# A change to a kernel

A Trainium2 kernel in raw Bass. Each change is traced through the code before it is run; then its result is given, and at the end why.

## The inputs

From the reference program:

~~~python
D_MODEL = 1024
BATCH = 1
SEQ = 2048
DEPTH = 1
DEC_BATCH = 8
DEC_SEQ = 4
PAST_LEN = 16384
PAGE_SIZE = 128
D_MIX = D_MODEL
CONV_CH = D_MIX // 2
CONV_WIDTH = 31
CONV_GROUPS = 4
MLSTM_HEADS = 4
MLSTM_WIDTH = D_MIX - CONV_CH
MLSTM_HEAD_DIM = MLSTM_WIDTH // MLSTM_HEADS
MLSTM_CHUNK = 64
D_FF = ((8 * D_MODEL // 3 + 127) // 128) * 128
FFN_CONV_WIDTH = 3
PLE_DIM = 256
EPS = 1e-6
OFF_Q = 2 * CONV_CH
OFF_K = OFF_Q + MLSTM_WIDTH
OFF_V = OFF_K + MLSTM_WIDTH
OFF_O = OFF_V + MLSTM_WIDTH
OFF_I = OFF_O + MLSTM_WIDTH
OFF_F = OFF_I + MLSTM_HEADS
IN_COLS = OFF_F + MLSTM_HEADS
kernel_name = "hymba_conformer_mlstm_convffn_step"
_drawn_inputs = setup_inputs
def setup_inputs(seed: int = 0) -> dict:
    key = jax.random.key(seed)
    ks = jax.random.split(key, 32)
    nrm = jax.random.normal
    f32 = jnp.float32
    def gain(kk, n):
        return 1.0 + 0.05 * nrm(kk, (DEPTH, n), f32)
    return {
        "x_prompt": nrm(ks[0], (BATCH, SEQ, D_MODEL), f32),
        "x_sample": nrm(ks[1], (DEC_BATCH, DEC_SEQ, D_MODEL), f32),
        "p_prompt": nrm(ks[2], (DEPTH, BATCH, SEQ, PLE_DIM), f32),
        "p_sample": nrm(ks[3], (DEPTH, DEC_BATCH, DEC_SEQ, PLE_DIM), f32),
        "state_conv_mix": 0.5 * nrm(ks[4], (DEPTH, DEC_BATCH, CONV_WIDTH - 1, CONV_CH), f32),
        "state_mlstm_C": 0.3 * nrm(ks[5], (DEPTH, DEC_BATCH, MLSTM_HEADS, MLSTM_HEAD_DIM, MLSTM_HEAD_DIM), f32),
        "state_mlstm_n": 0.5 * jnp.abs(nrm(ks[6], (DEPTH, DEC_BATCH, MLSTM_HEADS, MLSTM_HEAD_DIM), f32)),
        "state_mlstm_m": nrm(ks[7], (DEPTH, DEC_BATCH, MLSTM_HEADS), f32),
        "state_conv_ffn": nrm(ks[8], (DEPTH, DEC_BATCH, FFN_CONV_WIDTH - 1, 2 * D_FF), f32),
        "g_mix_pre": gain(ks[9], D_MODEL),
        "w_in": nrm(ks[10], (DEPTH, D_MODEL, IN_COLS), f32) * D_MODEL ** -0.5,
        "b_igate": 0.1 * nrm(ks[11], (DEPTH, MLSTM_HEADS), f32),
        "b_fgate": 3.0 + 0.5 * nrm(ks[12], (DEPTH, MLSTM_HEADS), f32),
        "w_conv_mix": nrm(ks[13], (DEPTH, CONV_WIDTH, CONV_CH), f32) * CONV_WIDTH ** -0.5,
        "b_conv_mix": 0.02 * nrm(ks[14], (DEPTH, CONV_CH), f32),
        "g_conv_norm": gain(ks[15], CONV_CH),
        "b_conv_norm": 0.02 * nrm(ks[16], (DEPTH, CONV_CH), f32),
        "g_mlstm_norm": gain(ks[17], MLSTM_WIDTH),
        "w_out": nrm(ks[18], (DEPTH, D_MIX, D_MODEL), f32) * D_MIX ** -0.5,
        "g_mix_post": gain(ks[19], D_MODEL),
        "g_ffn_pre": gain(ks[20], D_MODEL),
        "w_up": nrm(ks[21], (DEPTH, D_MODEL, 2 * D_FF), f32) * D_MODEL ** -0.5,
        "w_conv_ffn": nrm(ks[22], (DEPTH, FFN_CONV_WIDTH, 2 * D_FF), f32) * FFN_CONV_WIDTH ** -0.5,
        "b_conv_ffn": 0.02 * nrm(ks[23], (DEPTH, 2 * D_FF), f32),
        "w_down": nrm(ks[24], (DEPTH, D_FF, D_MODEL), f32) * D_FF ** -0.5,
        "g_ffn_post": gain(ks[25], D_MODEL),
        "g_ple": gain(ks[26], D_MODEL),
        "w_ple": nrm(ks[27], (DEPTH, PLE_DIM, D_MODEL), f32) * PLE_DIM ** -0.5,
        "w_ple_gate": nrm(ks[28], (DEPTH, D_MODEL, D_MODEL), f32) * D_MODEL ** -0.5,
    }
def setup_inputs(seed=0):
    import zlib
    import numpy as np
    out = dict(_drawn_inputs(seed))
    spreads = {}
    factors = {'b_conv_mix': 2.679, 'b_conv_norm': 4.698, 'b_conv_ffn': 3.649, 'g_ple': 23.189}
    for name, (base, spread) in spreads.items():
        noise = np.random.default_rng([zlib.crc32(name.encode()), seed]).standard_normal(out[name].shape)
        drawn = base * np.exp(spread * noise) if base else spread * noise
        out[name] = jnp.asarray(drawn.astype(out[name].dtype))
    for name, factor in factors.items():
        out[name] = (out[name] * factor).astype(out[name].dtype)
    return out
~~~

## The kernel

This version passes the check below. Parts that the changes do not touch are left out, as marked.

~~~python
from contextlib import ExitStack
import numpy as np
import concourse.bass as bass
from concourse import mybir
ALU = mybir.AluOpType
ACT = mybir.ActivationFunctionType
F32 = mybir.dt.float32
F32R = mybir.dt.float32r
BF16 = mybir.dt.bfloat16
P = 128
D = 1024
KD = D // P
SEQ, DEC_B, DEC_S = 2048, 8, 4
SAMP = DEC_B * DEC_S
TOK = SEQ + SAMP
NBLK = 5
T = TOK // NBLK
TP = T - SAMP
NCH = 4
GATES = 36
LC = T // NCH
LL = TP // NCH
CW = 31
CT = 4
H = 4
DF = 2816
FT = DF // P
FH = FT // 2
PLE = 2
EPS = 1e-6
E1 = P + 1
GROUPS = 108
UNITS = 108
FRONT = 12
EARLY = 8
LATE = FRONT - EARLY
# ... lines 37 to 44 stand in the diff
        self.g_dna = self.g_upa + 2 * FH
        self.g_upb = self.g_dna + KD
        self.g_dnb = self.g_upb + 2 * FH
        self.g_next = self.g_dnb + KD
        self.g_fin = self.g_next + (0 if last else LATE)
        self.u_dna = self.g_upa + 2 * FH
        self.u_upb = self.u_dna + FH
        self.u_dnb = self.u_upb + 2 * FH
        self.u_next = self.u_dnb + FH
        self.u_fin = self.u_next + (0 if last else LATE)
AT = {last: Places(last) for last in (False, True)}
def blocks_of(g, last):
    at = AT[last]
    if g < at.g_dna:
        return [(g, k) for k in range(KD)]
    if g < at.g_upb:
        return [(at.u_dna + n // 8, n % 8) for n in range((g - at.g_dna) * FH, (g - at.g_dna + 1) * FH)]
    if g < at.g_dnb:
        return [(at.u_upb + g - at.g_upb, k) for k in range(KD)]
    if g < at.g_next:
        return [(at.u_dnb + n // 8, n % 8) for n in range((g - at.g_dnb) * FH, (g - at.g_dnb + 1) * FH)]
# ... lines 66 to 75 stand in the diff
USED_UP = {last: used_up(last) for last in (False, True)}
def product_order(last):
    out = []
    for g in range(FRONT, AT[last].g_fin + len(FIN)):
        n = len(blocks_of(g, last))
        if g in (AT[last].g_dna, AT[last].g_dnb):
            out += [(g, k) for k in range(n - 1)] + [(g + 1, k) for k in range(n - 1)]
            out += [(g, n - 1), (g + 1, n - 1)]
        elif g not in (AT[last].g_dna + 1, AT[last].g_dnb + 1):
            out += [(g, k) for k in range(n)]
    return out
def unit_ends(last):
# ... lines 88 to 90 left out
    parts = [(u, at) for u, at in ends.items() if at[1] != len(blocks_of(at[0], last)) - 1]
    return ends, {u: i for i, (u, _) in enumerate(parts)}, {at: u for u, at in parts}
UNIT_ENDS = {last: unit_ends(last) for last in (False, True)}
PARTS = len(UNIT_ENDS[False][1])
SPLITS = UNITS
W_EARLY, W_LATE, W_FIN = 86, 94, 98
SPLIT_UNITS = [u for u in range(FRONT + UNITS)
               if not G_EARLY <= u < G_EARLY + EARLY and not AT[False].u_next <= u < AT[False].u_fin]
SPLIT_NTH = {u: r for r, u in enumerate(SPLIT_UNITS)}
# ... lines 100 to 117 stand in the diff
    u = row - W_EARLY
    return u % RING, sum(v % RING == u % RING for v in range(u + 1))
VEC = {}
_at = 0
for _name, _n in (("g_mix_pre", 8), ("g_mix_post", 8), ("g_ffn_pre", 8), ("g_ffn_post", 8), ("g_ple", 8),
                  ("b_conv_mix", 4), ("g_conv_norm", 4), ("b_conv_norm", 4), ("g_mlstm_norm", 4),
                  ("b_conv_ffn", 2 * FT), ("w_conv_mix", CT * CW), ("w_conv_ffn", 3 * 2 * FT)):
    VEC[_name] = _at
# ... lines 126 to 132 stand in the diff
class Signal:
    def __init__(self, sem, per, ring=0, unit=1):
        self.sem, self.per, self.ring, self.unit = sem, per, ring, unit
    def done(self, blk, k):
        return blk * (self.per * self.unit) + (self.ring + k) * self.unit
    def free(self, blk, j):
        return blk * (self.per * self.unit) + (j + 1) * self.unit
def hymba_layer(nc, t):
    ctx = ExitStack()
    with ctx:
        def sb(name, shape, dt=F32):
            return ctx.enter_context(nc.sbuf_tensor(name, shape, dt))
# ... lines 145 to 156 left out
        mix_room = sb("mix_room", [P, 2970])
# ... lines 158 to 161 left out
        cv = sb("cv", [P, CT, T])
# ... lines 163 to 169 left out
        ident = sb("ident", [P, P])
# ... lines 171 to 179 left out
        q_dec = out_room[:, 5 * (E1 + P):5 * (E1 + P) + DEC_B * SAMP]
        mixf = out_room[:, 4 * T:8 * T].rearrange("p (c t) -> p c t", c=4)
        conv_tok = f_room[:, 16 * T:16 * T + CT * 4 * P].rearrange("p (c n e) -> p c n e", c=CT, e=P)
        wv_dec_a = f_room[:, 14 * T:14 * T + 6 * E1].rearrange("p (b e) -> p b e", e=E1)
        wv_dec_b = mix_room[:, 1680 + DEC_B * E1:1680 + (DEC_B + 2) * E1].rearrange("p (b e) -> p b e", e=E1)
        sq = temp_room[:, 0:4 * T].rearrange("p (r t) -> p r t", r=4)
        hf = temp_room[:, 4 * T:8 * T].rearrange("p (r t) -> p r t", r=4)
        h_tok = temp_room[:, 0:H * 5 * E1].rearrange("p (h c e) -> p h c e", h=H, e=E1)
        wexp = temp_room[:, H * 5 * E1:H * 5 * E1 + T]
        ext = temp_room[:, 0:4 * 434].rearrange("p (r s t) -> p r s t", r=2, s=2)
        wv = mix_room[:, 0:4 * E1].rearrange("p (c e) -> p c e", e=E1)
        c_st = mix_room[:, 516:516 + 4 * E1].rearrange("p (c e) -> p c e", e=E1)
# ... lines 192 to 198 stand in the diff
        p_raw = qkv_tiles[:, 0:2, :]
        x_next_a = rows[:, 0:4, :]
        x_next_b = qkv_tiles[:, 2:6, :]
        glu_v = mix_room[:, 0:2 * T].rearrange("p (r t) -> p r t", r=2)
        glu_s = mix_room[:, 2 * T:4 * T].rearrange("p (r t) -> p r t", r=2)
# ... lines 204 to 225 left out
        m0, m1, m2, m3, m4, m5 = (ctx.enter_context(nc.psum_tensor(f"m{i}", [P, 512], F32)) for i in range(6))
# ... lines 227 to 240 left out
        s_evac = signal("s_evac", GROUPS, ring=2)
# ... lines 242 to 251 left out
        s_xres = signal("s_xres", 16)
        s_gluuse = signal("s_gluuse", 4, ring=2)
        s_conv = signal("s_conv", 4)
        s_t1 = signal("s_t1", 4)
        s_ctok = signal("s_ctok", 4)
        s_lnvar = signal("s_lnvar", 3)
        s_lnstd = signal("s_lnstd", 3)
        s_ln = signal("s_ln", 8)
        s_t2 = signal("s_t2", 8)
        s_mixf = signal("s_mixf", 8)
# ... lines 262 to 292 left out
        s_phi = signal("s_phi", 1)
        s_plo = signal("s_plo", 1)
        s_ple = signal("s_ple", 8)
        s_fgate = signal("s_fgate", 8)
        s_fin = signal("s_fin", 8)
# ... lines 298 to 305 left out
        def _(sp):
# ... lines 307 to 358 left out
            sp.wait_ge(s_fin.sem, s_fin.done(NBLK - 1, KD))
# ... lines 360 to 365 left out
            sp.wait_ge(s_yout.sem, s_yout.done(NBLK - 1, 1))
            sp.wait_ge(s_cout.sem, 16 * H)
        @block.gpsimd
        def _(pool):
            def low_part(n, r):
                slot = split_at(r) % RING
                pool.wait_ge(s_hi.sem, n + 1)
                nc.gpsimd.tensor_tensor(w[:, slot, 1, :], w_raw[:, r % RAW, :], w[:, slot, 0, :].bitcast(F32),
                                        ALU.subtract).then_inc(s_w[slot].sem, 16)
# ... lines 375 to 384 left out
        def _(pe):
# ... lines 386 to 392 left out
            def group(blk, last, g, act, ready=None, part=None, then=None):
                    blocks = blocks_of(g, last)
                    if part is None or part[0] == 0:
                        pe.wait_ge(s_evac.sem, s_evac.free(blk, g))
                    seen = None if part is None or part[0] == 0 else blocks[part[0] - 1][0]
                    for n in range(*(part or (0, len(blocks)))):
                        u, b = blocks[n]
                        if u != seen:
                            pe.wait_ge(s_w[u % RING].sem, s_w[u % RING].done(blk, u // RING + 1))
                            seen = u
                        if ready:
                            ready(n)
                        cols = slice(b * P, b * P + P)
                        ins = split_product(proj[g % 2][:, 0:T], w[:, u % RING, 0, cols], w[:, u % RING, 1, cols],
                                            act[:, n, 0, :], act[:, n, 1, :], n == 0, n == len(blocks) - 1)
                        if (g, n) in UNIT_ENDS[last][2]:
                            ins.then_inc(s_part.sem, 1)
                        if n == len(blocks) - 1:
                            ins.then_inc(s_proj.sem, 1)
                        elif not last and g == G_EARLY + EARLY - 1:
                            ins.then_inc(s_hread.sem, 1)
                        if then and n in then:
                            then[n]()
            def norm_total(blk, n, sums=m4):
                pe.wait_ge(s_squse.sem, s_squse.done(blk, 8 * n + 8))
                for c in range(NCH):
                    ins = mm(sums[0:LC, c:c + 1], sq_sum[:, c * LC:(c + 1) * LC], ones[:, 0:1], start=(c == 0),
                             stop=True, skip_group_check=True)
                ins.then_inc(s_total.sem, 1)
            def norm_spread(blk, n, bank=m3):
                    pe.wait_ge(s_rstd.sem, s_rstd.done(blk, n + 1))
                    for c in range(NCH):
                        ins = nc.tensor.transpose(bank[:, c * LC:(c + 1) * LC], rstd[0:LC, c:c + 1].to_broadcast((LC, P)),
                                                  ident[0:LC, 0:LC])
                    ins.then_inc(s_rb.sem, 1)
# ... lines 428 to 435 left out
            def two_groups(blk, last, g, act, ready):
                for n in range(KD):
                    group(blk, last, g, act, ready, (n, n + 1))
                    group(blk, last, g + 1, act, None, (n, n + 1))
            norm_total(0, 0, sums=m5)
            norm_spread(0, 0, bank=m2)
            for i in range(FRONT):
                group(0, False, i, h, (lambda n: pe.wait_ge(s_h.sem, s_h.done(0, n + 1))) if i == 0 else None)
            gates()
            def program(blk, last):
                L = LL if last else LC
                def wait_h(m):
                    return lambda n: pe.wait_ge(s_h.sem, s_h.done(blk, 8 * m + n + 1))
                def row_columns():
                    pe.wait_ge(s_row.sem, s_row.done(blk, 1))
                    for c in range(NCH):
                        ins = nc.tensor.transpose(m0[0:L, c * 96:(c + 1) * 96], stack[0:96, c * L:(c + 1) * L],
                                                  ident[0:96, 0:96])
# ... lines 454 to 483 stand in the diff
                        pe.wait_ge(s_cuse.sem, s_cuse.done(blk, i))
                        if last:
                            pe.wait_ge(s_cnew.sem, i)
                    else:
                        pe.wait_ge(s_col.sem, s_col.done(blk, 1))
                    mm(m0[:, 0:T], sel[:, i, :], row_u, start=True, stop=False)
                    mm(m0[:, 0:T], ident_b[:, :], mask_b[:, int(last), :], start=False, stop=True)
                    pe.wait_ge(s_evac.sem, s_evac.done(blk, 12 + 3 * i + 3))
                    for c in range(NCH):
                        at = slice(c * L, (c + 1) * L)
                        ins = mm(m1[0:L, at], k[:, at], q[:, at], start=True, stop=True)
                    if last:
                        ins = mm(m1[0:SAMP, TP:T], k[:, TP:T], q[:, TP:T], start=True, stop=True)
# ... lines 497 to 504 left out
                def head_b(i):
# ... lines 506 to 510 left out
                    mm(m3[:, 0:E1], k_tok[0:L, 3, :], wv[0:L, 3, :], start=True, stop=True).then_inc(s_kv.sem, 1)
                def head_c(i):
                    q = qkv[:, i % 2, 0, :]
                    pe.wait_ge(s_cst.sem, s_cst.done(blk, i + 1))
                    for c in range(NCH):
                        at = slice(c * L, (c + 1) * L)
# ... lines 517 to 520 left out
                        ins = mm(inter_ps, q[:, at], state, start=True, stop=True)
                    ins.then_inc(s_c.sem, 1)
                def head_decode(i):
# ... lines 524 to 526 left out
                    mm(m1[0:SAMP, 0:E1], wexp[0:SAMP, TP:T], v1[0:SAMP, 4, :], start=True, stop=True)
                    for b in range(DEC_B):
                        mm(m1[0:SAMP, E1:2 * E1], q_dec[:, b * SAMP:(b + 1) * SAMP], c_dec[:, b, :],
                           start=(b == 0), stop=(b == DEC_B - 1))
                    for dst, values in ((m0, wv_dec_a[0:SAMP, 0:3, :]), (m2, wv_dec_a[0:SAMP, 3:6, :]),
                                        (m3, wv_dec_b[0:SAMP, :, :])):
                        ins = mm(dst[:, 0:values.shape[1] * E1], k_tok[0:SAMP, 4, :], values, start=True, stop=True)
                    ins.then_inc(s_dec.sem, 1)
                def wait_mix(n):
# ... lines 536 to 552 stand in the diff
                        head_b(i)
                    elif what == "C":
                        head_c(i)
                        if last:
                            head_decode(i)
                at = AT[last]
                n_next, n_mix, n_ffn, n_post, n_ple = (None, 1, 2, 3, 4) if last else (1, 2, 3, 4, 5)
                m_next, m_ffn, m_again, m_ple = (None, 1, None, 2) if last else (1, 2, 3, 4)
                def spread_of(n):
                    return lambda: norm_spread(blk, n)
                def total_of(n):
                    return lambda: norm_total(blk, n)
                for i in range(KD):
                    then = None
                    if not last and i == 2:
                        then = {5: lambda: norm_total(blk, n_next, sums=m5)}
                    elif not last and i == 3:
                        then = {2: lambda: norm_spread(blk, n_next, bank=m2)}
                    group(blk, last, G_OUT + i, f, wait_mix if i == 0 else None, (KD - 1, KD) if i < 2 else None, then)
# ... lines 572 to 576 left out
                else:
                    then = {0: {3: total_of(n_mix), 5: spread_of(n_mix)}, 4: {4: total_of(n_ffn)}, 5: {1: spread_of(n_ffn)}}
                    for i in range(EARLY):
                        group(blk, last, G_EARLY + i, h, wait_h(m_next) if i == 0 else None, None, then.get(i))
                for half, (up, down) in enumerate(((at.g_upa, at.g_dna), (at.g_upb, at.g_dnb))):
                    if half == 0:
                        two_groups(blk, last, up, h, wait_h(m_ffn))
                    for g in range(up + (2 if half == 0 else 0), up + 2 * FH):
                        group(blk, last, g, h)
                    def wait_f(n):
                        pe.wait_ge(s_f.sem, s_f.done(blk, half * FH + n + 1))
                    group(blk, last, down, f, wait_f, (0, FH - 1))
                    group(blk, last, down + 1, f, None, (0, FH - 1))
                    for i in range(KD):
                        group(blk, last, down + i, f, wait_f if i == 0 else None, (FH - 1, FH) if i < 2 else None)
# ... lines 592 to 599 stand in the diff
                        group(blk, last, at.g_next + i, h, wait_h(m_again) if i == 0 else None, None, then.get(i))
                    gates({5: total_of(n_ple)})
                pe.wait_ge(s_plo.sem, s_plo.done(blk, 1))
                for n, (kind, i) in enumerate(FIN):
                    if kind == "ple":
# ... lines 605 to 617 stand in the diff
            act.sem_inc(s_evac.sem, s_evac.ring)
            act.sem_inc(s_yout.sem, s_yout.unit)
            act.wait_ge(s_const.sem, 16 * n_const)
            fn(wg[:, 0, :, :], w_gates[:, :, 0:GATES], ACT.Copy).then_inc(s_gate_hi.sem, 1)
            act.wait_ge(s_setup.sem, SETUP)
            def high_part(u):
# ... lines 624 to 627 left out
                fn(w[:, u % RING, 0, :], w_raw[:, r % RAW, :], ACT.Copy).then_inc(s_hi.sem, 1)
# ... lines 629 to 642 left out
            def root(blk, n, sums=m4, total=None):
                act.wait_ge(s_total.sem, s_total.done(blk, total))
                fn(std[0:LC, :], sums[0:LC, 0:NCH], ACT.Sqrt, bias=eps[0:LC, :], scale=1.0 / D).then_inc(s_std.sem, 1)
            def high_h(blk, nth, m, i, dst, src):
                if nth is not None:
                    act.wait_ge(s_hf.sem, s_hf.done(blk, 8 * nth + i + 1))
                fn(dst[:, i, 0, :], src, ACT.Copy).then_inc(s_hhi.sem, 1)
            def front_group(blk, nth, i, split):
                g = i if not nth else G_EARLY + i if i < EARLY else AT[False].g_next + i - EARLY
                src, c = projected(blk, g), i // 2
                if i < EARLY:
                    if i % 2 == 0:
                        act.wait_ge(s_gluuse.sem, s_gluuse.free(blk, 4 * nth + c))
                        fn(glu_v[:, c % 2, :], src, ACT.Copy).then_inc(s_evac.sem, 1)
                    else:
                        fn(glu_s[:, c % 2, :], src, ACT.Sigmoid).then_inc(s_evac.sem, 1)
                else:
                    fn(sig_o[:, i - EARLY, :], src, ACT.Sigmoid).then_inc(s_evac.sem, 1)
# ... lines 661 to 689 left out
            def program(blk, last, split=False):
                L = LL if last else LC
                at = AT[last]
                n_next, n_mix, n_ffn, n_post, n_ple = (None, 1, 2, 3, 4) if last else (1, 2, 3, 4, 5)
                hf_next, hf_ffn, hf_ple = (None, 1, 2) if last else (1, 2, 3)
                m_next, m_ffn, m_again, m_ple = (None, 1, None, 2) if last else (1, 2, 3, 4)
                def mix_group(g):
                    i, n = divmod(g - 12, 3)
                    src = projected(blk, g)
                    fn(qkv[:, i % 2, n, :], src, ACT.Copy,
                       scale=float(P) ** -0.5 if n == 0 else 1.0).then_inc(s_evac.sem, 1)
                    split_next(blk, split, g)
                def columns():
# ... lines 703 to 711 left out
                    fn(decay_row[:, 0:4], stack[32:32 + H, L - 1:NCH * L:L], ACT.Exp).then_inc(s_col.sem, 1)
                def conv_tokens():
                    for c in range(CT):
                        act.wait_ge(s_t1.sem, s_t1.done(blk, c + 1))
                        fn(conv_tok[0:LC, c, :, :], m5[0:LC, 0:NCH * P].rearrange("p (n e) -> p n e", e=P),
                           ACT.Copy).then_inc(s_ctok.sem, 1)
                def batch_root(batch):
                    n = len(BATCHES[batch]) * (NCH + (1 if batch and last else 0))
                    act.wait_ge(s_lnvar.sem, s_lnvar.done(blk, batch + 1))
                    fn(ln_std[0:LC, 0:n], ln_mv[0:LC, 0:n, 1], ACT.Sqrt, bias=eps[0:LC, :]).then_inc(s_lnstd.sem, 1)
                def conv_features():
                    for c in range(CT):
                        act.wait_ge(s_t2.sem, s_t2.done(blk, c + 1))
                        gain, bias = VEC["g_conv_norm"] + c, VEC["b_conv_norm"] + c
                        fn(mixf[:, c, :], m5[:, 0:T], ACT.Silu, bias=vecs[:, bias:bias + 1],
                           scale=vecs[:, gain:gain + 1]).then_inc(s_mixf.sem, 1)
                        high_mix(c)
                def high_mix(i):
                    act.wait_ge(s_mixf.sem, s_mixf.done(blk, i + 1))
                    fn(f[:, i, 0, :], mixf[:, i % 4, :], ACT.Copy).then_inc(s_mixhi.sem, 1)
                def head_a(i):
# ... lines 733 to 738 left out
                    for c in range(NCH):
                        at = slice(c * L, (c + 1) * L)
# ... lines 741 to 746 left out
                    fn(k_tok[0:L, 0:NCH, :], m2[0:L, 0:NCH * P].rearrange("p (c e) -> p c e", e=P),
                       ACT.Copy).then_inc(s_ktok.sem, 1)
                def head_c(i):
# ... lines 750 to 759 left out
                    if last:
                        act.wait_ge(s_dec.sem, i + 1)
                        fn(inter[0:SAMP, 4, :], m1[0:SAMP, E1:2 * E1], ACT.Copy,
                           scale=winter[0:SAMP, 4, i:i + 1]).then_inc(s_decint.sem, 1)
# ... lines 764 to 792 left out
                for i in range(KD):
                    src = projected(blk, G_OUT + i)
                    fn(out[:, i, :], src, ACT.Copy).then_inc(s_evac.sem, 1)
                    split_next(blk, split, G_OUT + i)
                    act.wait_ge(s_evac.sem, s_evac.done(blk, G_OUT + i + 1))
# ... lines 798 to 804 left out
                def front(i):
                    if not last:
                        front_group(blk, 1, i, split)
                def ffn_squares(tiles):
                    for i in tiles:
                        act.wait_ge(s_xres.sem, s_xres.done(blk, i + 1))
                        square(blk, n_ffn, i, x[:, i, :])
                def ffn_high(tiles):
                    for i in tiles:
                        if not last:
                            if i < KD - 1:
                                act.wait_ge(s_hread.sem, s_hread.done(blk, i + 1))
                            else:
                                act.wait_ge(s_proj.sem, s_proj.done(blk, G_EARLY + EARLY))
                        high_h(blk, hf_ffn, m_ffn, i, h, hf[:, i % 4, :])
                act.dma_start(p_raw, t["p"][blk]).then_inc(s_p.sem, 16)
# ... lines 821 to 836 left out
                def up_pair(j, g):
# ... lines 838 to 844 left out
                    for n in range(2):
                        src = projected(blk, g + n)
                        if last:
                            fn(s[:, n, 2:2 + TP], src[:, 0:TP], ACT.Copy)
                            fn(dec[:, n, :, 2:2 + DEC_S], src[:, TP:T].rearrange("p (b r) -> p b r", r=DEC_S),
                               ACT.Copy).then_inc(s_evac.sem, 1)
                        else:
                            fn(s[:, n, 2:2 + T], src, ACT.Copy).then_inc(s_evac.sem, 1)
# ... lines 853 to 859 left out
                def high_f(j):
                    act.wait_ge(s_ff.sem, s_ff.done(blk, j + 1))
                    fn(f[:, j % FH, 0, :], facc[:, j % 3, 1, 0:T], ACT.Copy).then_inc(s_fhi.sem, 1)
                for half, (up, down) in enumerate(((at.g_upa, at.g_dna), (at.g_upb, at.g_dnb))):
                    first = half * FH
# ... lines 865 to 874 left out
                    for i in range(KD):
                        src = projected(blk, down + i)
                        if half == 0:
                            fn(out[:, i, :], src, ACT.Copy).then_inc(s_evac.sem, 1)
# ... lines 879 to 882 left out
                        fn(hf[:, i % 4, :], src, ACT.Copy).then_inc(s_evac.sem, 1)
# ... lines 884 to 893 left out
                def ple_squares(tiles):
                    for k in tiles:
                        act.wait_ge(s_xres.sem, s_xres.done(blk, KD + k + 1))
                        square(blk, n_ple, k, x[:, k, :])
                def ple_high(tiles):
                    for k in tiles:
                        high_h(blk, hf_ple, m_ple, k, f, hf[:, k % 4, :])
                def finish(n):
# ... lines 902 to 910 stand in the diff
                        fn(sig_t[:, i % 2, :], src, ACT.Sigmoid).then_inc(s_evac.sem, 1)
                    split_next(blk, split, at.g_fin + n)
                root(blk, n_post, total=4 if last else 5)
# ... lines 914 to 949 stand in the diff
        def _(dve):
            v = nc.vector
            dve.sem_inc(s_gluuse.sem, s_gluuse.ring)
            dve.sem_inc(s_fconv.sem, s_fconv.ring)
            for dst, value in ((a_ext[:, :, :], 0.0), (m_row[:, :], 0.0), (c_carry[:, :, :], 0.0),
# ... lines 955 to 958 left out
            v.tensor_copy(ident_b[:, :], ident[:, :]).then_inc(s_setup.sem, 1)
            v.tensor_copy(mask_b[:, :, :], out_room[:, 0:2 * T].rearrange("p (n t) -> p n t", n=2)).then_inc(s_setup.sem, 1)
            dve.wait_ge(s_gate_hi.sem, 1)
            v.tensor_tensor(wg[:, 1, :, :], w_gates[:, :, 0:GATES], wg[:, 0, :, :].bitcast(F32),
                            ALU.subtract).then_inc(s_setup.sem, 1)
            dve.wait_ge(s_setup.sem, SETUP)
            def program(blk, last, next_last=False, first=False, opening=False):
                L = LL if last else LC
                step = [0]
                at = AT[last]
                n_next, n_mix, n_ffn, n_post, n_ple = (None, 1, 2, 3, 4) if last else (1, 2, 3, 4, 5)
                hf_next, hf_ffn, hf_ple = (None, 1, 2) if last else (1, 2, 3)
                m_next, m_ffn, m_again, m_ple = (None, 1, None, 2) if last else (1, 2, 3, 4)
# ... lines 972 to 978 left out
                def link(ins):
                    after(mark(ins))
                def col(name, i):
                    return vecs[:, VEC[name] + i:VEC[name] + i + 1]
                def inverse_root(n):
                    dve.wait_ge(s_std.sem, s_std.done(blk, n + 1))
                    v.reciprocal(rstd[0:LC, :], std[0:LC, :]).then_inc(s_rstd.sem, 1)
# ... lines 986 to 994 left out
                def low_h(m, i, dst, src):
                    dve.wait_ge(s_hhi.sem, s_hhi.done(blk, 8 * m + i + 1))
                    v.tensor_tensor(dst[:, i, 1, :], src, dst[:, i, 0, :].bitcast(F32),
                                    ALU.subtract).then_inc(s_h.sem, 1)
                def scaled(m, gain, i):
                    if i >= 4:
                        dve.wait_ge(s_h.sem, s_h.done(blk, 8 * m + i - 3))
                    v.scalar_tensor_tensor(hf[:, i % 4, :], x[:, i, :], col(gain, i), m3[:, 0:T], ALU.mult,
                                           ALU.mult).then_inc(s_hf.sem, 1)
                def normalise_first(n, m, gain, count):
                    dve.wait_ge(s_rb.sem, s_rb.done(blk, n + 1))
                    for i in range(count):
                        scaled(m, gain, i)
                def normalise_rest(m, gain, dst, count):
                    for i in range(KD):
                        low_h(m, i, dst, hf[:, i % 4, :])
                        if i + count < KD:
                            scaled(m, gain, i + count)
                def normalise_next(m, tiles):
                    for i in tiles:
                        v.scalar_tensor_tensor(x_next(i), x_next(i), col("g_mix_pre", i), m2[:, 0:T], ALU.mult,
                                               ALU.mult).then_inc(s_hf.sem, 1)
# ... lines 1017 to 1020 left out
                def add_residual(n, gain, n_after):
                    dve.wait_ge(s_rb.sem, s_rb.done(blk, n + 1))
                    marks = []
                    for i in range(KD + 1):
# ... lines 1025 to 1027 left out
                        if i:
                            after(marks[i - 1])
                            v.tensor_tensor(x[:, i - 1, :], x[:, i - 1, :], out[:, i - 1, :],
                                            ALU.add).then_inc(s_xres.sem, 1)
# ... lines 1032 to 1034 left out
                def glu(c, lst, nth):
# ... lines 1036 to 1038 left out
                    dve.wait_ge(s_evac.sem, s_evac.done(blk, nth * G_EARLY + 2 * c + 2))
                    a, s = glu_v[:, c % 2, :], glu_s[:, c % 2, :]
                    if lst:
                        v.tensor_tensor(a_dec[:, c, :, CW - 1:], a[:, TP:T].rearrange("p (b r) -> p b r", r=DEC_S),
                                        s[:, TP:T].rearrange("p (b r) -> p b r", r=DEC_S), ALU.mult)
                        v.tensor_tensor(a_ext[:, c, CW - 1:CW - 1 + TP], a[:, 0:TP], s[:, 0:TP],
                                        ALU.mult).then_inc(s_gluuse.sem, 1)
                    else:
                        v.tensor_tensor(a_ext[:, c, CW - 1:], a, s, ALU.mult).then_inc(s_gluuse.sem, 1)
                def conv(pair, lst, nth, marks, taps):
                    n = TP if lst else T
                    for k in taps:
                        for c in (2 * pair, 2 * pair + 1):
# ... lines 1052 to 1066 left out
                            else:
                                ins = v.scalar_tensor_tensor(acc[:, 0:n], a_ext[:, c, k:k + n], wt, acc[:, 0:n],
                                                             ALU.mult, ALU.add)
                            if k == CW - 1:
                                ins.then_inc(s_conv.sem, 1)
                            else:
                                marks.append(mark(ins))
                def make_rows(lst, nth):
                    L = LL if lst else LC
# ... lines 1076 to 1078 left out
                    if lst:
                        first = slice(TP, T, DEC_S)
# ... lines 1081 to 1127 left out
                def batch_stats(batch):
                    pieces = pieces_of(batch)
                    for k, (i, n, size) in enumerate(pieces):
                        if batch == 0 and n == 0:
                            dve.wait_ge(s_ctok.sem, s_ctok.done(blk, i + 1))
# ... lines 1133 to 1138 left out
                def batch_apply(batch):
                    pieces = pieces_of(batch)
                    dve.wait_ge(s_lnstd.sem, s_lnstd.done(blk, batch + 1))
                    link(v.reciprocal(ln_rs[0:LC, 0:len(pieces)], ln_std[0:LC, 0:len(pieces)]))
                    for i in BATCHES[batch]:
# ... lines 1144 to 1149 left out
                        ins.then_inc(s_ln.sem, 1)
                def low_mix(i):
                    dve.wait_ge(s_mixhi.sem, s_mixhi.done(blk, i + 1))
                    v.tensor_tensor(f[:, i, 1, :], mixf[:, i % 4, :], f[:, i, 0, :].bitcast(F32),
                                    ALU.subtract).then_inc(s_mix.sem, 1)
                def head_a(i):
# ... lines 1156 to 1166 left out
                    if last:
# ... lines 1168 to 1173 left out
                        for b in range(DEC_B):
                            at = b * (SAMP + DEC_S)
# ... lines 1176 to 1182 left out
                    v.tensor_tensor(wexp[0:L, 0:NCH * L], wexp[0:L, 0:NCH * L], m1[0:L, 0:NCH * L],
                                    ALU.mult).then_inc(s_pm.sem, 1)
                def head_b(i):
# ... lines 1186 to 1188 left out
                    for c in range(NCH):
                        kv = m2[:, c * E1:(c + 1) * E1] if c < 3 else m3[:, 0:E1]
                        dst = c_st[:, c + 1, :] if c < 3 else c_carry[:, i, :]
                        ins = v.scalar_tensor_tensor(dst, c_st[:, c, :], decay[:, c:c + 1], kv, ALU.mult, ALU.add)
# ... lines 1193 to 1204 left out
                def head_c(i):
# ... lines 1206 to 1208 left out
                    v.tensor_tensor(h_tok[0:L, i, 3, :], m1[0:L, 0:E1], inter[0:L, 3, :], ALU.add).then_inc(s_cuse.sem, 1)
                    dve.wait_ge(s_cuse.sem, s_cuse.done(blk, i + 1))
                    divide(i, 0, NCH, L)
                    if last:
# ... lines 1213 to 1217 left out
                        for src, b0, nb in ((m0, 0, 3), (m2, 3, 3), (m3, 6, 2)):
                            ins = v.tensor_tensor(c_dec[:, b0:b0 + nb, :], c_dec[:, b0:b0 + nb, :],
# ... lines 1220 to 1239 left out
                def mixed(i):
                    dve.wait_ge(s_t2.sem, s_t2.done(blk, 4 + i + 1))
                    v.scalar_tensor_tensor(mixf[:, i, :], m5[:, 0:T], col("g_mlstm_norm", i), sig_o[:, i, :], ALU.mult,
                                           ALU.mult).then_inc(s_mixf.sem, 1)
# ... lines 1244 to 1284 left out
                def conv_ffn(j):
                    wide = 432 if last else T
                    s, acc = ext[:, j % 2], facc[:, j % 3]
                    dve.wait_ge(s_evac.sem, s_evac.done(blk, (at.g_upa + 2 * j if j < FH else at.g_upb + 2 * (j - FH)) + 2))
                    marks = [None, None]
                    for k in range(3):
                        for n in range(2):
# ... lines 1292 to 1295 left out
                            else:
                                after(marks[n])
                                ins = v.scalar_tensor_tensor(dst, src, wt, dst, ALU.mult, ALU.add)
# ... lines 1299 to 1302 left out
                    if last:
# ... lines 1304 to 1306 left out
                        v.tensor_copy(up_tail[:, j, :, :], s[:, :, TP:TP + 2]).then_inc(s_fconv.sem, 1)
                    else:
                        v.tensor_copy(up_tail[:, j, :, :], s[:, :, T:T + 2]).then_inc(s_fconv.sem, 1)
                def gated(j):
                    acc = facc[:, j % 3]
                    dve.wait_ge(s_fgelu.sem, s_fgelu.done(blk, j + 1))
                    if last:
                        val, gate = (acc[:, n, TP:432].rearrange("p (b r) -> p b r", r=2 + DEC_S) for n in range(2))
                        v.tensor_tensor(acc[:, 1, 0:TP], acc[:, 0, 0:TP], acc[:, 1, 0:TP], ALU.mult)
                        v.tensor_tensor(acc[:, 1, TP:T].rearrange("p (b r) -> p b r", r=DEC_S), val[:, :, 2:],
                                        gate[:, :, 2:], ALU.mult).then_inc(s_ff.sem, 1)
                    else:
                        v.tensor_tensor(acc[:, 1, 0:T], acc[:, 0, 0:T], acc[:, 1, 0:T], ALU.mult).then_inc(s_ff.sem, 1)
                def low_f(j):
                    dve.wait_ge(s_fhi.sem, s_fhi.done(blk, j + 1))
                    v.tensor_tensor(f[:, j % FH, 1, :], facc[:, j % 3, 1, 0:T], f[:, j % FH, 0, :].bitcast(F32),
                                    ALU.subtract).then_inc(s_f.sem, 1)
# ... lines 1324 to 1327 left out
                for half, first in enumerate((0, FH)):
                    for j in range(first, first + FH):
# ... lines 1330 to 1333 left out
                        conv_next(half, range(j - first + 10 * half, j - first + 10 * half + 1))
                    gated(first + FH - 1)
                    low_f(first + FH - 1)
# ... lines 1337 to 1339 left out
                for i in range(KD):
                    dve.wait_ge(s_evac.sem, s_evac.done(blk, at.g_dnb + i + 1))
                    v.tensor_tensor(out[:, i, :], out[:, i, :], hf[:, i % 4, :], ALU.add).then_inc(s_dnadd.sem, 1)
                    if not last and i in (2, 3):
                        low_next(m_again, range(4 * i - 8, 4 * i - 4))
                    elif i < 2:
                        conv_next(1, range(21 + 5 * i, 26 + 5 * i))
                    if i >= 4:
                        sum_squares(n_post, range(4) if i == 4 else [i - 1])
                sum_squares(n_post, [KD - 1])
                inverse_root(n_post)
                add_residual(n_post, "g_ffn_post", n_ple)
                dve.wait_ge(s_phi.sem, s_phi.done(blk, 1))
# ... lines 1353 to 1367 stand in the diff
                steps = STEPS_DVE + (STEPS_OPENING if opening else 0)
                assert last or next_last or step[0] == steps, f"{steps} steps are {step[0]}"
# ... lines 1370 to 1376 stand in the diff
SETUP = 12
STEPS_FIRST = 96
STEPS_OPENING = 30
STEPS_DVE = 310
STEPS_ACT = 3
def kernel(**inputs):
# ... lines 1383 to 1385 left out
    def tokens(prompt, sample):
        rows = np.concatenate([prompt.reshape(SEQ, -1), sample.reshape(SAMP, -1)], axis=0)
        return rows.reshape(NBLK, T, -1, P).transpose(0, 3, 2, 1)
# ... lines 1389 to 1415 left out
    for name, at in VEC.items():
# ... lines 1417 to 1482 left out
~~~

## The check

Each version is built for the chip and then run in the instruction-level simulator with its race detector on. The run must end, and the outputs must be finite and agree with the reference within bounds. A version can fail by a data race, a semaphore race, a deadlock, NaN or inf, wrong values, a read of memory that it has not written, or a refusal by the build. The simulator fills memory that was never written with NaN and refuses most reads of bytes that still belong to an earlier tile.

## Change 1, to the kernel above

~~~diff
--- before.py
+++ after.py
@@ -37,8 +37,7 @@
 G_OUT, G_EARLY = 24, 32
 RAW = 2
 RING = 3
-FIN = ([("ple", i) for i in range(4)] + [("gate", i) for i in range(4)]
-       + [("ple", i) for i in range(4, 8)] + [("gate", i) for i in range(4, 8)])
+FIN = [("ple", i) for i in range(KD)] + [("gate", i) for i in range(KD)]
 class Places:
     def __init__(self, last):
         self.g_upa = G_EARLY + (0 if last else EARLY)
@@ -66,10 +65,9 @@
     if g < at.g_fin:
         return [(at.u_next + g - at.g_next, k) for k in range(KD)]
     kind, i = FIN[g - at.g_fin]
-    first = at.u_fin + 5 * (i // 4)
     if kind == "ple":
-        return [(first, (i % 4) * PLE + k) for k in range(PLE)]
-    return [(first + 1 + i % 4, k) for k in range(KD)]
+        return [(at.u_fin + i // 4, (i % 4) * PLE + k) for k in range(PLE)]
+    return [(at.u_fin + 2 + i, k) for k in range(KD)]
 def used_up(last):
     ends = {u: g for g in range(AT[last].g_fin + len(FIN)) for u, _ in blocks_of(g, last)}
     return {g: [u for u in sorted(ends) if ends[u] == g] for g in range(AT[last].g_fin + len(FIN))}
@@ -100,18 +98,20 @@
 assert len(SPLIT_UNITS) == SPLITS
 def split_at(r):
     return SPLIT_UNITS[r]
+def fin_row(i):
+    return W_FIN + (5 * i if i < 2 else i - 1 + (i >= 6))
 def source_of(u, last):
     if u < FRONT:
         return W_EARLY + u
     if u < G_EARLY:
         return u - FRONT
     if last:
-        return u - FRONT if u < AT[True].u_fin else W_FIN + u - AT[True].u_fin
+        return u - FRONT if u < AT[True].u_fin else fin_row(u - AT[True].u_fin)
     if u < G_EARLY + EARLY:
         return W_EARLY + u - G_EARLY
     if u < AT[False].u_next:
         return u - FRONT - EARLY
-    return W_LATE + u - AT[False].u_next if u < AT[False].u_fin else W_FIN + u - AT[False].u_fin
+    return W_LATE + u - AT[False].u_next if u < AT[False].u_fin else fin_row(u - AT[False].u_fin)
 def stores_before(u):
     return sum(split_at(r) % RING == u % RING and split_at(r) < u for r in range(SPLITS))
 def stores_until(row):
@@ -126,7 +126,7 @@
     _at += _n
 NVEC = _at
 MIX = [("g", 12), ("g", 13), ("rows", 0), ("g", 14), ("A", 0), ("g", 15), ("B", 0), ("g", 16), ("C", 0),
-       ("g", 17), ("T1", 0), ("A", 1), ("g", 18), ("root", 0), ("B", 1), ("g", 19), ("C", 1), ("T2", 0), ("g", 20),
+       ("T1", 0), ("g", 17), ("A", 1), ("g", 18), ("root", 0), ("B", 1), ("g", 19), ("C", 1), ("T2", 0), ("g", 20),
        ("A", 2), ("g", 21), ("B", 2), ("g", 22), ("C", 2), ("g", 23), ("A", 3), ("root", 1), ("half", 0),
        ("B", 3), ("T2", 1), ("half", 1), ("C", 3), ("more", 0), ("more", 1), ("root", 2), ("T2", 2)]
 BATCHES = ((0, 1, 2, 3), (4, 5, 6), (7,))
@@ -192,7 +192,7 @@
         inter = mix_room[:, 1032:1032 + 5 * E1].rearrange("p (c e) -> p c e", e=E1)
         c_dec = mix_room[:, 1680:1680 + DEC_B * E1].rearrange("p (b e) -> p b e", e=E1)
         facc = mix_room[:, 0:6 * 434].rearrange("p (r s t) -> p r s t", r=3, s=2)
-        ple_t = mix_room[:, 0:4 * T].rearrange("p (r t) -> p r t", r=4)
+        ple_t = out
         sq_sum = mix_room[:, 5 * T:6 * T]
         sig_t = mix_room[:, 4 * T:6 * T].rearrange("p (r t) -> p r t", r=2)
         qkv_tiles = qkv[:, :, :, :].rearrange("p r n t -> p (r n) t")
@@ -454,30 +454,28 @@
                     if last:
                         ins = nc.tensor.transpose(m0[0:SAMP, 384:480], stack[0:96, TP:T], ident[0:96, 0:96])
                     ins.then_inc(s_rowT.sem, 1)
-                def conv_to_tokens():
-                    for c in range(CT):
-                        pe.wait_ge(s_conv.sem, s_conv.done(blk, c + 1))
-                        if c:
-                            pe.wait_ge(s_ctok.sem, s_ctok.done(blk, c))
-                        for n in range(NCH):
-                            ins = nc.tensor.transpose(m5[0:LC, n * P:(n + 1) * P], cv[:, c, n * LC:(n + 1) * LC],
-                                                      ident[:, :])
-                        ins.then_inc(s_t1.sem, 1)
-                def mix_to_features(batch):
-                    for i in BATCHES[batch]:
-                        pe.wait_ge(s_ln.sem, s_ln.done(blk, i + 1))
-                        if i:
-                            pe.wait_ge(s_mixf.sem, s_mixf.done(blk, i))
-                        for n in range(NCH):
-                            if batch == 0:
-                                ins = nc.tensor.transpose(m5[:, n * LC:(n + 1) * LC], conv_tok[0:LC, i, n, :],
-                                                          ident[0:LC, 0:LC])
-                            else:
-                                ins = nc.tensor.transpose(m5[:, n * L:(n + 1) * L], h_tok[0:L, i - 4, n, 0:P],
-                                                          ident[0:L, 0:L])
-                        if batch and last:
-                            ins = nc.tensor.transpose(m5[:, TP:T], h_tok[0:SAMP, i - 4, 4, 0:P], ident[0:SAMP, 0:SAMP])
-                        ins.then_inc(s_t2.sem, 1)
+                def conv_to_tokens(c):
+                    pe.wait_ge(s_conv.sem, s_conv.done(blk, c + 1))
+                    if c:
+                        pe.wait_ge(s_ctok.sem, s_ctok.done(blk, c))
+                    for n in range(NCH):
+                        ins = nc.tensor.transpose(m5[0:LC, n * P:(n + 1) * P], cv[:, c, n * LC:(n + 1) * LC],
+                                                  ident[:, :])
+                    ins.then_inc(s_t1.sem, 1)
+                def mix_to_features(i):
+                    pe.wait_ge(s_ln.sem, s_ln.done(blk, i + 1))
+                    if i:
+                        pe.wait_ge(s_mixf.sem, s_mixf.done(blk, i))
+                    for n in range(NCH):
+                        if i < CT:
+                            ins = nc.tensor.transpose(m5[:, n * LC:(n + 1) * LC], conv_tok[0:LC, i, n, :],
+                                                      ident[0:LC, 0:LC])
+                        else:
+                            ins = nc.tensor.transpose(m5[:, n * L:(n + 1) * L], h_tok[0:L, i - 4, n, 0:P],
+                                                      ident[0:L, 0:L])
+                    if i >= CT and last:
+                        ins = nc.tensor.transpose(m5[:, TP:T], h_tok[0:SAMP, i - 4, 4, 0:P], ident[0:SAMP, 0:SAMP])
+                    ins.then_inc(s_t2.sem, 1)
                 def head_a(i):
                     q, k, v = (qkv[:, i % 2, n, :] for n in range(3))
                     if i:
@@ -536,17 +534,17 @@
                     pe.wait_ge(s_mix.sem, s_mix.done(blk, n + 1))
                 for what, i in MIX:
                     if what == "g":
-                        group(blk, last, i, h)
+                        turn = {17: conv_to_tokens, 20: mix_to_features}.get(i)
+                        group(blk, last, i, h, then=turn and {2 * c: (lambda c=c: turn(c)) for c in range(CT)})
                     elif what == "half":
                         group(blk, last, G_OUT + i, f, wait_mix if i == 0 else None, (0, CT))
                     elif what == "more":
                         group(blk, last, G_OUT + i, f, wait_mix if i == 0 else None, (CT, KD - 1))
                     elif what == "rows":
                         row_columns()
-                    elif what == "T1":
-                        conv_to_tokens()
-                    elif what == "T2":
-                        mix_to_features(i)
+                    elif what == "T2" and i > 0:
+                        for k in BATCHES[i]:
+                            mix_to_features(k)
                     elif what == "A":
                         head_a(i)
                     elif what == "B":
@@ -592,8 +590,6 @@
                 if last:
                     norm_total(blk, n_post)
                     norm_spread(blk, n_post)
-                    norm_total(blk, n_ple)
-                    norm_spread(blk, n_ple)
                 else:
                     then = {0: {4: total_of(n_post), 6: spread_of(n_post)}}
                     for i in range(LATE):
@@ -605,13 +601,15 @@
                         group(blk, last, at.g_fin + n, f[:, KD:KD + PLE])
                         if i == 0 and not last:
                             norm_spread(blk, n_ple)
+                        elif i == KD - 1 and last:
+                            norm_total(blk, n_ple)
+                            norm_spread(blk, n_ple)
                     elif i == 0:
                         two_groups(blk, last, at.g_fin + n, f, wait_h(m_ple))
                     elif i > 1:
                         group(blk, last, at.g_fin + n, f)
-            with pe.Fori(0, NBLK - 1) as blk:
-                program(blk, False)
-            program(NBLK - 1, True)
+            for blk in range(NBLK):
+                program(blk, blk == NBLK - 1)
         @block.scalar
         def _(act):
             fn = nc.scalar.activation
@@ -902,9 +900,8 @@
                     kind, i = FIN[n]
                     src = projected(blk, at.g_fin + n)
                     if kind == "ple":
-                        if i >= 4:
-                            act.wait_ge(s_fin.sem, s_fin.done(blk, i - 3))
-                        fn(ple_t[:, i % 4, :], src, ACT.Copy).then_inc(s_evac.sem, 1)
+                        act.wait_ge(s_xres.sem, s_xres.done(blk, KD + i + 1))
+                        fn(ple_t[:, i, :], src, ACT.Copy).then_inc(s_evac.sem, 1)
                     else:
                         if i >= 2:
                             act.wait_ge(s_fin.sem, s_fin.done(blk, i - 1))
@@ -914,36 +911,33 @@
                 front(EARLY)
                 act.wait_ge(s_p.sem, s_p.done(blk, 1))
                 fn(f[:, KD:KD + PLE, 0, :], p_raw, ACT.Copy).then_inc(s_phi.sem, 1)
-                ple_squares([0])
-                front(EARLY + 1)
-                ple_squares(range(1, 4))
-                front(EARLY + 2)
-                ple_squares(range(4, 7))
-                front(EARLY + 3)
-                ple_squares([7])
-                root(blk, n_ple, total=5 if last else 6)
                 if last:
+                    for i in range(KD):
+                        ple_squares([i])
+                        finish(i)
+                    root(blk, n_ple, total=5)
                     ple_high(range(KD))
-                    for n in range(4):
-                        finish(n)
                 else:
-                    finish(0)
-                    ple_high(range(3))
-                    finish(1)
-                    ple_high(range(3, 5))
-                    finish(2)
-                    ple_high(range(5, 6))
-                    finish(3)
-                    ple_high(range(6, KD))
+                    ple_squares([0])
+                    front(EARLY + 1)
+                    ple_squares(range(1, 4))
+                    front(EARLY + 2)
+                    ple_squares(range(4, 7))
+                    front(EARLY + 3)
+                    ple_squares([7])
+                    root(blk, n_ple, total=6)
+                    for i in range(KD):
+                        finish(i)
+                        ple_high([i])
                     gate_rows(blk, 1)
-                for n in range(4, len(FIN)):
+                for n in range(KD, len(FIN)):
                     finish(n)
                 for half in range(2):
                     act.wait_ge(s_fin.sem, s_fin.done(blk, 4 * half + 4))
                     act.dma_start(t["y"][blk, :, 4 * half:4 * half + 4],
                                   x[:, 4 * half:4 * half + 4, :]).then_inc(s_yout.sem, 16)
             program(0, False, split=True)
-            with act.Fori(1, NBLK - 1) as blk:
+            for blk in range(1, NBLK - 1):
                 program(blk, False)
             program(NBLK - 1, True)
         @block.vector
@@ -1353,15 +1347,15 @@
                 v.tensor_tensor(f[:, KD:KD + PLE, 1, :], p_raw, f[:, KD:KD + PLE, 0, :].bitcast(F32),
                                 ALU.subtract).then_inc(s_plo.sem, 1)
                 inverse_root(n_ple)
-                normalise_first(n_ple, m_ple, "g_ple", 1)
-                normalise_rest(m_ple, "g_ple", f, 1)
+                normalise_first(n_ple, m_ple, "g_ple", 4)
+                normalise_rest(m_ple, "g_ple", f, 4)
                 if not last:
                     make_rows(next_last, 1)
                 for n, (kind, i) in enumerate(FIN):
                     if kind == "ple":
                         continue
                     dve.wait_ge(s_evac.sem, s_evac.done(blk, at.g_fin + n + 1))
-                    link(v.tensor_tensor(sig_t[:, i % 2, :], sig_t[:, i % 2, :], ple_t[:, i % 4, :], ALU.mult))
+                    link(v.tensor_tensor(sig_t[:, i % 2, :], sig_t[:, i % 2, :], ple_t[:, i, :], ALU.mult))
                     v.tensor_tensor(x[:, i, :], x[:, i, :], sig_t[:, i % 2, :], ALU.add).then_inc(s_fin.sem, 1)
                 if next_last:
                     step3[0] = step[0]
@@ -1370,7 +1364,7 @@
             step3 = [0]
             program(0, False, first=True)
             program(0, False, opening=True)
-            with dve.Fori(1, NBLK - 2) as blk:
+            for blk in range(1, NBLK - 2):
                 program(blk, False)
             program(NBLK - 2, False, next_last=True)
             program(NBLK - 1, True)
~~~

### Trace

1. Diff, hunk by hunk.
- `FIN`: eight ple groups, then eight gate groups.
- `blocks_of`: units `u_fin`, `u_fin+1` for ple, `u_fin+2+i` for gates.
- `fin_row`, `source_of`: unit to weight row.
- `MIX`: `("T1", 0)` moves ahead of `("g", 17)`.
- `ple_t = out`, replacing `mix_room[:, 0:4*T]`.
- `conv_to_tokens(c)`, `mix_to_features(i)`: one tile per call, bank `m5`, run inside groups 17 and 20 by `then`.
- PE tail: in the last block the total and spread of `n_ple` move behind ple group 7.
- Fori loops on PE, ACT and DVE become Python ranges.
- ACT `finish`: waits on `s_xres`, writes `ple_t[:, i]`.
- ACT tail: new order of `ple_squares`, `finish`, `root`, `ple_high`.
- DVE: `normalise_*` count 4, `ple_t[:, i]` read.

2. Group and unit counts. Non-last: g_upa 40, g_dna 62, g_upb 70, g_dnb 92, g_next 100, g_fin 104, end 120 = 108 + 12. Last: g_fin 92, end 108. Unit `u_fin` serves ple 0..3 (4 × 2 blocks), `u_fin+1` serves ple 4..7, then eight gate units: ten as before. Gates 0 and 1 interleave and need two consecutive units, which fit `RING = 3`.

3. Does `fin_row` match a layout with rows ordered ple, gates 0-3, ple, gates 4-7? i=0 gives 98+0, i=1 gives +5, i=2..5 give +1..+4, i=6 gives 6-1+1=+6, i=9 gives +9. This is a permutation and agrees with the old `first` arithmetic. The loads using it are left out.

4. `T1` and `T2` inside groups. PE group 17 first waits for evacuation of group 15, since `s_evac.free` with ring 2 needs g-1 evacuations. After n = 0, 2, 4, 6 it calls `conv_to_tokens(0..3)`. Trip c=1 waits `s_ctok` 1 of the block, given by ACT in `conv_tokens`. ACT must reach `conv_tokens` before it waits for group 17; the `MIX` move puts it there. Had it stayed behind, ACT would wait for `s_proj` of 17 while PE waited for `s_ctok`. For group 20, `T2` 0 already precedes it, and `conv_features` gives `s_mixf` per tile. The transposes go to `m5`, not the `proj` bank being accumulated (`proj` is defined out of sight). `turn` is looked up late, but the lambdas run inside the same `group` call. Batches 1 and 2 still run from the `T2` branch.

5. `ple_t = out`. In `add_residual`, tile i-1 of `out` is read by the add that increments `s_xres`. `finish(i)` waits `s_xres.done(blk, KD + i + 1)`, the count given by the add of tile i, before ACT writes `out[:, i]`. DVE reads `ple_t[:, i]` after waiting for the gate evacuation, which ACT completes later than the ple evacuation and whose count includes it. Next block's writes to `out` by ACT follow its `s_fin` waits for 4 and 8 tiles. Whether `make_rows` touches `out_room` is in left-out lines. Both copies are SBUF fp32 operands written by ACT from PSUM, which is legal.

6. `hf` ring with count 4: `normalise_first` writes slots 0..3; `normalise_rest` does `low_h(i)` then `scaled(i+4)`, which waits `s_h` at 8m+i+1, the increment of that `low_h`. ACT's `high_h` i needs only `s_hf` i+1. The last trip is i=3 writing tile 7, then `low_h` 4..7. This closes. `link` is called equally often, so the step assertion is unaffected.

7. Non-last tail. ACT runs all eight `ple_squares`, then `root(total=6)`, then `finish(i)`, `ple_high([i])`. PE computes the `n_ple` total inside `gates({5: total_of(n_ple)})`, waits `s_plo`, runs ple 0, then spreads. `finish(0)` needs only ple 0. `ple_high([0])` needs `s_hf`, hence the spread, which needs `s_rstd`, which DVE gives after `s_std` from `root`. PE's ple 2 waits for evacuation of ple 0, already done. No cycle here; blocks 0..3 can go through on the printed lines.

8. Last tail, blk = 4. ACT order is now: `s_phi` increment, then `ple_squares([0])`, `finish(0)`, `ple_squares([1])`, `finish(1)`, and so on. `finish(0)` calls `projected(4, 92)`, which needs group 92 from PE. What does group 92 need? PE order: total and spread of `n_post`, then `pe.wait_ge(s_plo.sem, s_plo.done(blk, 1))`, value 5, then the `FIN` loop. `s_plo` gets one increment per block, so the fifth must come from block 4.

9. Who gives it? DVE order: `inverse_root(n_post)`, `add_residual(n_post, "g_ffn_post", n_ple)`, `dve.wait_ge(s_phi.sem, ...)`, the low part with `.then_inc(s_plo.sem, 1)`, `inverse_root(n_ple)`. `s_phi` is already given. Does `add_residual` need ACT squares 1..7? Its body is partly left out, but the DVE calls settle it. PE's `norm_total(blk, n_ple)` waits `s_squse` at 8n+8, eight sums of squares in `sq_sum`, which DVE's `sum_squares` makes. `inverse_root(n_ple)` waits for the root of that total, so the DVE sums must precede it. Between the preceding `inverse_root(n_post)` and that call, the only printed call that can hold them is `add_residual`, which receives `n_ple` as `n_after`. It precedes the `s_plo` increment.

10. Can the sums finish from square 0 alone? No: the sum of tile 1 reads a square that ACT makes in `ple_squares([1])`, queued behind `finish(0)`. The circle is: ACT `finish(0)` waits for PE group 92; PE waits for `s_plo` = 5; DVE waits in `add_residual` for ACT's square 1; ACT is in `finish(0)`. The Trainium skill gives ScalarE and VectorE strict FIFO queues, so square 1 cannot pass the blocked evacuation. The old order ran all eight squares before any `finish`, which avoided this.

11. Is there a way out if `s_proj` already holds the value? Group 92's increment comes only from its own last product, behind the `s_plo` wait. The two-deep `proj` ring does not help, since PE never starts the group.

12. The unrolled loops cover the same blocks: PE 0..4, ACT 1..3 plus the outer ones, DVE 1, 2 plus the outer ones. Counts use plain integers; nothing changes.

13. Weighing: the row map, `m5` interleave and `out` aliasing close on printed lines, apart from unseen aliases of `out_room`. The last-block cycle holds on every schedule. The forecast is a hang in block 4, with ACT, PE and DVE waiting on each other.

Verdict before the run: it deadlocks (chance of passing: 4 in 100).

### Result

The version deadlocked.

~~~text
DeadlockException: Deadlock detected!
simulate(): machine quiescent with 5 timeline(s) still parked — deadlock:
  Core 0: DVE waits for ACT, ACT waits for PE, PE waits for DVE.
  The program has branches, so an instruction said to be still to come may never run.
  Core 0: DVE is stuck at I-27203 (EventSemaphore, just before kernel.py:987): s_sq (Sem120) is 193 and must be >= 194. ACT I-20914 (Activation, kernel.py:640) would add 1, but comes 3 instructions after I-20910, where ACT is stuck; 6 more instructions would add to it.
  Core 0: ACT is stuck at I-20910 (EventSemaphore, just before kernel.py:904): s_proj (Sem118) is 524 and must be >= 525. PE I-16928 (Matmult, kernel.py:392) would add 1, but comes 6 instructions after I-16922, where PE is stuck; 15 more instructions would add to it.
  Core 0: PE is stuck at I-16922 (EventSemaphore, just before kernel.py:390): s_plo (Sem172) is 4 and must be >= 5. DVE I-27235 (TensorTensor, kernel.py:1347) would add 1, but comes 21 instructions after I-27203, where DVE is stuck.
  Core 0: PL is stuck at I-27313 (EventSemaphore, just after kernel.py:373): barrier_Pool_Activation_PE_DVE_SP_gather (Sem96) is 0 and must be >= 4. ACT I-27304 (Drain, just after kernel.py:937) would add 1, but comes 57 instructions after I-20910, where ACT is stuck; 3 more instructions would add to it.
  Core 0: SP is stuck at I-1165 (DMACopy, kernel.py:338): s_proj (Sem118) is 524 and must be >= 528. PE I-16928 (Matmult, kernel.py:392) would add 1, but comes 6 instructions after I-16922, where PE is stuck; 15 more instructions would add to it.
~~~

## Trying a fix

Steps 8 to 10 found this circle. DVE's `s_sq` 193 of 194 is square 1, ACT's `s_proj` 524 of 525 is group 92, and PE's `s_plo` 4 of 5 is the low part queued behind `add_residual`. That part needs only `s_phi`, so it can go first.

~~~diff
--- before.py
+++ after.py
@@ -1343,8 +1343,8 @@
                 sum_squares(n_post, [KD - 1])
                 inverse_root(n_post)
-                add_residual(n_post, "g_ffn_post", n_ple)
                 dve.wait_ge(s_phi.sem, s_phi.done(blk, 1))
                 v.tensor_tensor(f[:, KD:KD + PLE, 1, :], p_raw, f[:, KD:KD + PLE, 0, :].bitcast(F32),
                                 ALU.subtract).then_inc(s_plo.sem, 1)
+                add_residual(n_post, "g_ffn_post", n_ple)
                 inverse_root(n_ple)
                 normalise_first(n_ple, m_ple, "g_ple", 4)
~~~

PE can now run the ple groups while DVE is in `add_residual`, so each `finish(i)` returns and the next square follows. In other blocks `s_phi` waits for group 100, whose spread needs only the earlier `inverse_root(n_post)`. No count changes, and `s_xres` still guards `out`. The remaining risk is a race or wait in left-out lines of the last tail, which the hang hid; a pass is likelier. Chance of passing: 85 in 100.

The patched version passed the check.

The pass confirms the cure in the simulator; the patched version was not run on a chip. The circle is gone and the interleaved last tail stays. The move adds more order than needed: in blocks 0 to 3, which had no circle, `add_residual` now also waits for `s_phi`, behind ACT's evacuation of group 100, giving up the overlap of the two. Moving it only under `if last:` would avoid that. No single hunk was tested alone.

## Why change 1 failed

The deciding rule comes from the code and the message: three in-order instruction streams wait on each other in a circle. The Trainium skill's page on debugging hangs lists unsatisfiable semaphore waits as a cause, so a chip would hang too (not run). Before the change, ACT issued all eight squares before any `finish`, so `add_residual` could end and the low part follow it.

The trace in hindsight. The forecast was right, and steps 8 to 10 decided it. Step 9 rested on the partly left-out body of `add_residual` and inferred its sums of squares from the order of the DVE calls; the stall on `s_sq` supports that. Step 7's claim that blocks 0 to 3 go through is borne out by `s_plo` at 4 and `s_proj` at 524. Step 5's doubt about `out_room` in left-out lines is not settled by the deadlock, but the patched version keeps `ple_t = out` and passed the simulator.

To carry over. When an evacuation is moved in among one engine's work items, follow what its matmul group waits for on the third engine. Check that the increment is not queued there behind a loop that needs the first engine's remaining items, and do this separately for the last block when its order differs.
